# A change to a kernel

A Trainium2 kernel in Tile. Each change is traced through the code before it is run; then its result is given, and at the end why.

## The reference

~~~python
import numpy as np
def setup_inputs():
    batch, c_in, h, w, c_out, k = 16, 64, 64, 64, 64, 3
    return {
        "x": np.random.randn(batch, c_in, h, w).astype(np.float32),
        "weight": np.random.randn(c_out, c_in, k, k).astype(np.float32) * 0.1,
        "residual": np.random.randn(batch, c_out, h, w).astype(np.float32),
    }
def reference(x: np.ndarray, weight: np.ndarray, residual: np.ndarray) -> np.ndarray:
    batch, c_in, h, w = x.shape
    c_out, _, k, _ = weight.shape
    pad = k // 2
    x_pad = np.pad(x, ((0, 0), (0, 0), (pad, pad), (pad, pad)), mode='constant')
    output = np.zeros((batch, c_out, h, w), dtype=np.float32)
    for b in range(batch):
        for co in range(c_out):
            for ci in range(c_in):
                for kh in range(k):
                    for kw in range(k):
                        output[b, co] += weight[co, ci, kh, kw] * x_pad[b, ci, kh:kh+h, kw:kw+w]
    return (output + residual).astype(np.float32)
import numpy as _np_drawn
_drawn = setup_inputs
def setup_inputs():
    _np_drawn.random.seed(180759298)
    return _drawn()
~~~

## The kernel

This version passes the check below.

~~~python
from contextlib import ExitStack
import concourse.bass as bass
import concourse.tile as tile
from concourse import bass_utils, mybir
from concourse._compat import with_exitstack
from concourse.masks import make_identity
FP32 = mybir.dt.float32
BF16 = mybir.dt.bfloat16
ADD = mybir.AluOpType.add
@with_exitstack
def kernel_body(
    ctx: ExitStack,
    tc: tile.TileContext,
    x: bass.AP,
    weight: bass.AP,
    residual: bass.AP,
    out: bass.AP,
):
    nc = tc.nc
    B, C, H, W = x.shape
    CO = weight.shape[0]
    K = weight.shape[2]
    assert C == 64 and CO == 64 and K == 3 and H == 64 and W == 64 and B == 16
    NPIX = H * W
    NPAIR = B // 2
    J = H // 2
    JC = 8
    NCHUNK = J // JC
    NXR = 3
    res_bc = residual.rearrange("b c h w -> (b c) (h w)")
    out_bc = out.rearrange("b c h w -> (b c) (h w)")
    x_bc = x.rearrange("b c h w -> (b c) (h w)")
    w_flat = weight.rearrange("co ci kh kw -> co (ci kh kw)")
    pool = ctx.enter_context(tc.tile_pool(name="pool", bufs=1))
    psum = ctx.enter_context(tc.tile_pool(name="psum", bufs=2, space=bass.MemoryType.PSUM))
    ident = pool.tile([64, 64], FP32)
    ro = [pool.tile([128, NPIX], FP32, name=f"ro{p}") for p in range(NPAIR)]
    xr = [pool.tile([128, NPIX], FP32, name=f"xr{i}") for i in range(NXR)]
    xp = [pool.tile([128, J + 1, W], BF16, name=f"xp{i}") for i in range(4)]
    wdup = ro[NPAIR - 1][0:64, 0:1152].rearrange("p (d f) -> p d f", d=2)
    wl = pool.tile([128, 2, 3, 2, 64], BF16)
    def load_x(p):
        nc.sync.dma_start(out=xr[p % NXR][:, :], in_=x_bc[128 * p : 128 * p + 128, :])
    def load_ro(p):
        nc.sync.dma_start(out=ro[p][:, :], in_=res_bc[128 * p : 128 * p + 128, :])
    def pack(n):
        p, im = divmod(n, 2)
        hp = slice(64 * im, 64 * im + 64)
        x4 = xr[p % NXR].rearrange("q (j two w) -> q j two w", two=2, w=W)
        t = xp[n % 4]
        first = nc.vector.tensor_copy if n < 2 else nc.scalar.copy
        first(out=t[64:128, 0:J, :], in_=x4[hp, :, 0, :])
        nc.scalar.copy(out=t[0:64, 1 : J + 1, :], in_=x4[hp, :, 1, :])
    def convolve(n):
        t = xp[n % 4]
        ps = psum.tile([128, NCHUNK, JC, W], FP32, name="ps")
        order = [(1, 0), (1, 1), (0, 0), (0, 1), (2, 0), (2, 1)]
        for i, (kw, d) in enumerate(order):
            xlo, xhi = max(0, 1 - kw), min(W, W + 1 - kw)
            for c in range(NCHUNK):
                j0 = JC * c
                nc.tensor.matmul(
                    out=ps[:, c, :, xlo:xhi],
                    lhsT=wl[:, d, kw, :, :].rearrange("q r c -> q (r c)"),
                    rhs=t[:, j0 + d : j0 + d + JC, xlo + kw - 1 : xhi + kw - 1],
                    start=i == 0,
                    stop=i == len(order) - 1,
                    skip_group_check=True,
                )
        return ps
    def add(n, ps):
        p, im = divmod(n, 2)
        hp = slice(64 * im, 64 * im + 64)
        o4 = ro[p].rearrange("q (j two w) -> q j two w", two=2, w=W)
        psj = ps.rearrange("q c j w -> q (c j) w")
        for par in range(2):
            nc.vector.tensor_tensor(
                out=o4[hp, :, par, :], in0=psj[64 * par : 64 * par + 64, :, :], in1=o4[hp, :, par, :], op=ADD
            )
    def store(p):
        nc.sync.dma_start(out=out_bc[128 * p : 128 * p + 128, :], in_=ro[p][:, :])
    with tc.manual_schedule():
        nc.gpsimd.dma_start(out=wdup[:, 0, :], in_=w_flat[:, :])
        make_identity(nc, ident[:, :])
        for p in range(NXR):
            load_x(p)
            load_ro(p)
        for t in xp:
            nc.vector.memset(t[0:64, 0, :], 0.0)
            nc.vector.memset(t[64:128, J, :], 0.0)
        nc.vector.memset(wl[0:64, 0, :, 1, :], 0.0)
        nc.vector.memset(wl[64:128, 1, :, 0, :], 0.0)
        nc.vector.tensor_copy(out=wdup[:, 1, :], in_=wdup[:, 0, :])
        wdup3 = wdup.rearrange("p d (ci t) -> p (d ci) t", t=9)
        tp = psum.tile([128, NCHUNK, JC, W], FP32, name="ps")
        for t in range(9):
            nc.tensor.transpose(out=tp[:, t // 8, t % 8, :], in_=wdup3[:, :, t], identity=ident[:, :])
        tpf = tp.rearrange("p c j w -> p (c j) w")
        for half, d, par, kh in (
            (0, 0, 0, 0),
            (1, 0, 0, 1),
            (1, 0, 1, 0),
            (0, 1, 0, 2),
            (0, 1, 1, 1),
            (1, 1, 1, 2),
        ):
            hp = slice(64 * half, 64 * half + 64)
            nc.vector.tensor_copy(out=wl[hp, d, :, par, :], in_=tpf[hp, 3 * kh : 3 * kh + 3, :])
        pack(0)
        pack(1)
        for n in range(B):
            ps = convolve(n)
            if n + 2 < B:
                pack(n + 2)
            p, im = divmod(n, 2)
            if im == 0 and p + NXR < NPAIR:
                load_x(p + NXR)
                load_ro(p + NXR)
            add(n, ps)
            if n >= 9 and n % 2 == 1:
                store((n - 9) // 2)
        for p in range((B - 9) // 2 + 1, NPAIR):
            store(p)
_INS = ['x', 'weight', 'residual']
_OUTS = [((16, 64, 64, 64), 'float32')]
def kernel(**inputs):
    import numpy as _np
    import concourse.bacc as _bacc
    import concourse.tile as _tile
    from concourse import mybir as _mybir
    from concourse.bass_utils import run_bass_kernel_spmd as _run
    nc = _bacc.Bacc("TRN2", target_bir_lowering=False, num_devices=1)
    arrays, args = {}, []
    for name in _INS:
        a = _np.ascontiguousarray(inputs[name])
        if a.dtype.kind in "iu":
            a = a.astype(_np.int64)
        arrays[f"in_{name}_dram"] = a
        args.append(nc.dram_tensor(f"in_{name}_dram", a.shape, _mybir.dt.from_np(a.dtype), kind="ExternalInput").ap())
    for i, (shape, dtype) in enumerate(_OUTS):
        dt = _mybir.dt.from_np(_np.dtype(dtype))
        args.append(nc.dram_tensor(f"out_{i}_dram", shape, dt, kind="ExternalOutput").ap())
    with _tile.TileContext(nc) as tc:
        kernel_body(tc, *args)
    r = _run(nc, [arrays], core_ids=[0])
    got = tuple(r.results[0][f"out_{i}_dram"] for i in range(len(_OUTS)))
    return got[0]
~~~

## The check

Each version is built for the chip and then run in the instruction-level simulator with its race detector on. The run must end, and the outputs must be finite and agree with the reference within bounds. A version can fail by a data race, a semaphore race, a deadlock, NaN or inf, wrong values, a read of memory that it has not written, or a refusal by the build. The simulator fills memory that was never written with NaN and refuses most reads of bytes that still belong to an earlier tile. Tile gives a tile its slot at its first write; tiles of one tag take their slots in the order in which the code first writes them, while other ready work may be reordered; a deadlock over slots is found when the kernel is built. The race detector takes semaphore waits and drains, with what follows from them, as order. Queue order serves between TensorE's matmuls and transposes, except in the row-tile case below; on another engine it does not order a compute instruction's write after an earlier compute instruction's read, whatever the distance. It also counts as data races, when nothing orders them, two engines on one PSUM bank and 32-partition quadrant, reads included; two matmuls from different row tiles of one tiling mode into one bank and quadrant; and two Pool instructions in which different Q7 cores both read or both write the same 16 partitions, the cores being counted from each operand's start partition. A wait on an engine's compute instruction covers its earlier compute instructions. Most reads of SBUF or PSUM bytes last written under another tensor's name are refused, padding included.

## Change 1, to the kernel above

~~~diff
--- before.py
+++ after.py
@@ -7,6 +7,7 @@
 FP32 = mybir.dt.float32
 BF16 = mybir.dt.bfloat16
 ADD = mybir.AluOpType.add
+PE = mybir.EngineType.PE
 @with_exitstack
 def kernel_body(
     ctx: ExitStack,
@@ -27,100 +28,133 @@
     JC = 8
     NCHUNK = J // JC
     NXR = 3
+    NXP = 4
     res_bc = residual.rearrange("b c h w -> (b c) (h w)")
     out_bc = out.rearrange("b c h w -> (b c) (h w)")
     x_bc = x.rearrange("b c h w -> (b c) (h w)")
     w_flat = weight.rearrange("co ci kh kw -> co (ci kh kw)")
     pool = ctx.enter_context(tc.tile_pool(name="pool", bufs=1))
-    psum = ctx.enter_context(tc.tile_pool(name="psum", bufs=2, space=bass.MemoryType.PSUM))
+    psum = ctx.enter_context(tc.tile_pool(name="psum", bufs=1, space=bass.MemoryType.PSUM))
     ident = pool.tile([64, 64], FP32)
     ro = [pool.tile([128, NPIX], FP32, name=f"ro{p}") for p in range(NPAIR)]
     xr = [pool.tile([128, NPIX], FP32, name=f"xr{i}") for i in range(NXR)]
-    xp = [pool.tile([128, J + 1, W], BF16, name=f"xp{i}") for i in range(4)]
+    xp = [pool.tile([128, J + 1, W], BF16, name=f"xp{i}") for i in range(NXP)]
     wdup = ro[NPAIR - 1][0:64, 0:1152].rearrange("p (d f) -> p d f", d=2)
     wl = pool.tile([128, 2, 3, 2, 64], BF16)
+    ps = [psum.tile([128, NCHUNK, JC, W], FP32, name=f"ps{i}") for i in range(2)]
+    sem = lambda name: tc.alloc_semaphore(name)
+    s_w = sem("s_w")
+    s_x = [sem(f"s_x{p}") for p in range(NPAIR)]
+    s_r = [sem(f"s_r{p}") for p in range(NPAIR)]
+    s_out = sem("s_out")
+    s_id = sem("s_id")
+    s_wt = sem("s_wt")
+    s_pack = sem("s_pack")
+    s_bank = sem("s_bank")
+    s_conv = sem("s_conv")
+    s_add = sem("s_add")
     def load_x(p):
-        nc.sync.dma_start(out=xr[p % NXR][:, :], in_=x_bc[128 * p : 128 * p + 128, :])
+        nc.sync.dma_start(out=xr[p % NXR][:, :], in_=x_bc[128 * p : 128 * p + 128, :]).then_inc(s_x[p], 16)
     def load_ro(p):
-        nc.sync.dma_start(out=ro[p][:, :], in_=res_bc[128 * p : 128 * p + 128, :])
-    def pack(n):
-        p, im = divmod(n, 2)
-        hp = slice(64 * im, 64 * im + 64)
-        x4 = xr[p % NXR].rearrange("q (j two w) -> q j two w", two=2, w=W)
-        t = xp[n % 4]
-        first = nc.vector.tensor_copy if n < 2 else nc.scalar.copy
-        first(out=t[64:128, 0:J, :], in_=x4[hp, :, 0, :])
-        nc.scalar.copy(out=t[0:64, 1 : J + 1, :], in_=x4[hp, :, 1, :])
-    def convolve(n):
-        t = xp[n % 4]
-        ps = psum.tile([128, NCHUNK, JC, W], FP32, name="ps")
-        order = [(1, 0), (1, 1), (0, 0), (0, 1), (2, 0), (2, 1)]
-        for i, (kw, d) in enumerate(order):
-            xlo, xhi = max(0, 1 - kw), min(W, W + 1 - kw)
-            for c in range(NCHUNK):
-                j0 = JC * c
-                nc.tensor.matmul(
-                    out=ps[:, c, :, xlo:xhi],
-                    lhsT=wl[:, d, kw, :, :].rearrange("q r c -> q (r c)"),
-                    rhs=t[:, j0 + d : j0 + d + JC, xlo + kw - 1 : xhi + kw - 1],
-                    start=i == 0,
-                    stop=i == len(order) - 1,
-                    skip_group_check=True,
-                )
-        return ps
-    def add(n, ps):
-        p, im = divmod(n, 2)
-        hp = slice(64 * im, 64 * im + 64)
-        o4 = ro[p].rearrange("q (j two w) -> q j two w", two=2, w=W)
-        psj = ps.rearrange("q c j w -> q (c j) w")
-        for par in range(2):
-            nc.vector.tensor_tensor(
-                out=o4[hp, :, par, :], in0=psj[64 * par : 64 * par + 64, :, :], in1=o4[hp, :, par, :], op=ADD
+        nc.sync.dma_start(out=ro[p][:, :], in_=res_bc[128 * p : 128 * p + 128, :]).then_inc(s_r[p], 16)
+    def matmul(out_, lhsT, rhs, start, stop, ldweights):
+        e = nc.tensor
+        if ldweights:
+            return e.matmul(out=out_, lhsT=lhsT, rhs=rhs, start=start, stop=stop, skip_group_check=True)
+        return e.add_instruction(
+            mybir.InstMatmult(
+                name=nc.get_next_instruction_name(),
+                engine=PE,
+                ins=[e.lower_ap(rhs), e.lower_ap(lhsT)],
+                outs=[e.lower_ap(out_)],
+                start_tensor_calc=start,
+                stop_tensor_calc=stop,
+                tile_size=(128, 128),
+                tile_position=(0, 0),
+                bass_skip_group_check=True,
+                ldweights=False,
             )
-    def store(p):
-        nc.sync.dma_start(out=out_bc[128 * p : 128 * p + 128, :], in_=ro[p][:, :])
-    with tc.manual_schedule():
-        nc.gpsimd.dma_start(out=wdup[:, 0, :], in_=w_flat[:, :])
+        )
+    with tc.tile_critical(no_gpsimd_drain=True):
+        for p in range(NPAIR):
+            if p >= NXR:
+                nc.sync.wait_ge(s_conv, 2 * (p - NXR) + 2)
+            load_x(p)
+            if p == NPAIR - 1:
+                nc.sync.wait_ge(s_wt, 2)
+            load_ro(p)
+        for p in range(NPAIR):
+            nc.sync.wait_ge(s_add, 2 * p + 2)
+            nc.sync.dma_start(out=out_bc[128 * p : 128 * p + 128, :], in_=ro[p][:, :]).then_inc(s_out, 16)
+        nc.sync.wait_ge(s_out, 16 * NPAIR)
         make_identity(nc, ident[:, :])
-        for p in range(NXR):
-            load_x(p)
-            load_ro(p)
+        nc.gpsimd.sem_inc(s_id, 1)
+        nc.scalar.dma_start(out=wdup[:, 0, :], in_=w_flat[:, :]).then_inc(s_w, 16)
+        for n in range(B):
+            p, im = divmod(n, 2)
+            hp = slice(64 * im, 64 * im + 64)
+            x4 = xr[p % NXR].rearrange("q (j two w) -> q j two w", two=2, w=W)
+            t = xp[n % NXP]
+            if im == 0:
+                nc.scalar.wait_ge(s_x[p], 16)
+            if n >= NXP:
+                nc.scalar.wait_ge(s_conv, n - NXP + 1)
+            nc.scalar.copy(out=t[64:128, 0:J, :], in_=x4[hp, :, 0, :])
+            nc.scalar.copy(out=t[0:64, 1 : J + 1, :], in_=x4[hp, :, 1, :]).then_inc(s_pack, 1)
         for t in xp:
             nc.vector.memset(t[0:64, 0, :], 0.0)
             nc.vector.memset(t[64:128, J, :], 0.0)
         nc.vector.memset(wl[0:64, 0, :, 1, :], 0.0)
         nc.vector.memset(wl[64:128, 1, :, 0, :], 0.0)
-        nc.vector.tensor_copy(out=wdup[:, 1, :], in_=wdup[:, 0, :])
+        nc.vector.wait_ge(s_w, 16)
+        nc.vector.tensor_copy(out=wdup[:, 1, :], in_=wdup[:, 0, :]).then_inc(s_wt, 1)
+        nc.vector.wait_ge(s_wt, 2)
+        tpf = ps[0].rearrange("p c j w -> p (c j) w")
+        blocks = ((0, 0, 0, 0), (1, 0, 0, 1), (1, 0, 1, 0), (0, 1, 0, 2), (0, 1, 1, 1), (1, 1, 1, 2))
+        for half, d, par, kh in blocks:
+            hp = slice(64 * half, 64 * half + 64)
+            i = nc.vector.tensor_copy(out=wl[hp, d, :, par, :], in_=tpf[hp, 3 * kh : 3 * kh + 3, :])
+        i.then_inc(s_bank, 2)
+        for n in range(B):
+            p, im = divmod(n, 2)
+            hp = slice(64 * im, 64 * im + 64)
+            o4 = ro[p].rearrange("q (j two w) -> q j two w", two=2, w=W)
+            psj = ps[n % 2].rearrange("q c j w -> q (c j) w")
+            if im == 0:
+                nc.vector.wait_ge(s_r[p], 16)
+            nc.vector.wait_ge(s_conv, n + 1)
+            for par in range(2):
+                i = nc.vector.tensor_tensor(
+                    out=o4[hp, :, par, :], in0=psj[64 * par : 64 * par + 64, :, :], in1=o4[hp, :, par, :], op=ADD
+                )
+                if par == 0:
+                    i0 = i
+            i0.then_inc(s_add, 1)
+            i.then_inc(s_bank, 1)
+        nc.tensor.wait_ge(s_id, 1)
+        nc.tensor.wait_ge(s_wt, 1)
         wdup3 = wdup.rearrange("p d (ci t) -> p (d ci) t", t=9)
-        tp = psum.tile([128, NCHUNK, JC, W], FP32, name="ps")
         for t in range(9):
-            nc.tensor.transpose(out=tp[:, t // 8, t % 8, :], in_=wdup3[:, :, t], identity=ident[:, :])
-        tpf = tp.rearrange("p c j w -> p (c j) w")
-        for half, d, par, kh in (
-            (0, 0, 0, 0),
-            (1, 0, 0, 1),
-            (1, 0, 1, 0),
-            (0, 1, 0, 2),
-            (0, 1, 1, 1),
-            (1, 1, 1, 2),
-        ):
-            hp = slice(64 * half, 64 * half + 64)
-            nc.vector.tensor_copy(out=wl[hp, d, :, par, :], in_=tpf[hp, 3 * kh : 3 * kh + 3, :])
-        pack(0)
-        pack(1)
-        for n in range(B):
-            ps = convolve(n)
-            if n + 2 < B:
-                pack(n + 2)
-            p, im = divmod(n, 2)
-            if im == 0 and p + NXR < NPAIR:
-                load_x(p + NXR)
-                load_ro(p + NXR)
-            add(n, ps)
-            if n >= 9 and n % 2 == 1:
-                store((n - 9) // 2)
-        for p in range((B - 9) // 2 + 1, NPAIR):
-            store(p)
+            i = nc.tensor.transpose(out=ps[0][:, t // 8, t % 8, :], in_=wdup3[:, :, t], identity=ident[:, :])
+        i.then_inc(s_wt, 1)
+        with nc.Fori(0, B // NXP, 1, engines=[PE]):
+            for n in range(NXP):
+                nc.tensor.wait_ge(s_bank, 1).then_inc(s_bank, -1)
+                nc.tensor.wait_ge(s_pack, 1).then_inc(s_pack, -1)
+                order = [(1, 0), (1, 1), (0, 0), (0, 1), (2, 0), (2, 1)]
+                for i, (kw, d) in enumerate(order):
+                    xlo, xhi = max(0, 1 - kw), min(W, W + 1 - kw)
+                    for c in range(NCHUNK):
+                        j0 = JC * c
+                        m = matmul(
+                            ps[n % 2][:, c, :, xlo:xhi],
+                            wl[:, d, kw, :, :].rearrange("q r c -> q (r c)"),
+                            xp[n][:, j0 + d : j0 + d + JC, xlo + kw - 1 : xhi + kw - 1],
+                            i == 0,
+                            i == len(order) - 1,
+                            c == 0,
+                        )
+                m.then_inc(s_conv, 1)
 _INS = ['x', 'weight', 'residual']
 _OUTS = [((16, 64, 64, 64), 'float32')]
 def kernel(**inputs):
~~~

### Trace

1. The diff in order.
 - `PE`, `NXP = 4`: names only; `xp` still has four buffers.
 - `psum` goes to `bufs=1`, with two named tiles `ps0` and `ps1`, four banks each.
 - New semaphores: `s_w`, `s_x[p]`, `s_r[p]`, `s_out`, `s_id`, `s_wt`, `s_pack`, `s_bank`, `s_conv`, `s_add`.
 - `load_x`/`load_ro` gain increments of 16; `pack`, `convolve`, `add` and `store` are inlined.
 - `matmul` builds an instruction with `ldweights=False` for `c > 0`.
 - `manual_schedule` becomes `tile_critical(no_gpsimd_drain=True)`, with hand-written waits.
 - Sync issues all loads, then all stores; the weight DMA moves to the scalar queue; all packing is on ScalarE; VectorE does memsets, weight copies and adds; TensorE runs a `Fori` of 4 trips.

2. Space. `ps0` and `ps1` take 4 × 2 KiB each, 16 KiB per partition, exactly eight banks. The SBUF tiles are unchanged in shape and number. It fits.

3. Weight path. The scalar DMA writes `wdup[:, 0, :]` and adds 16 to `s_w`. VectorE waits 16, copies to `wdup[:, 1, :]`, and raises `s_wt` to 1. TensorE waits `s_wt` 1, runs nine transposes, and the last raises `s_wt` to 2. VectorE's `wait_ge(s_wt, 2)` then precedes the reads of `tpf`. `wdup` lies in `ro[7]`: does `load_ro(7)` overwrite it early? Sync's `wait_ge(s_wt, 2)` stands before it, and 2 implies that both the copy and the transposes have finished. Closed.

4. Identity. `nc.gpsimd.sem_inc(s_id, 1)` follows `make_identity`. The Trainium skill's PSUM page states that an increment on a sequencer-only instruction is no completion signal. How `sem_inc` is lowered is not printed, so whether the transposes can read `ident` early stays open. If it is a fault, it is of the unordered-access kind.

5. Input path. For p = 3, sync waits `s_conv` ≥ 2 before reloading `xr[0]`. Convolutions 0 and 1 follow packs 0 and 1 through `s_pack`, so ScalarE's reads of `xr[0]` are over. For p = 7 the wait is 10, covering packs 8 and 9 on `xr[1]`. ScalarE waits `s_x[p]` at each even n. For n = 4 it waits `s_conv` ≥ 1, so conv 0 has finished reading `xp[0]`; for n = 15 it waits 12, so conv 11 has finished with `xp[3]`. Closed.

6. Padding rows and weights. VectorE's memsets of `xp` and its writes of `wl` precede `i.then_inc(s_bank, 2)` on the last weight copy. A wait on that instruction covers the earlier ones. ScalarE writes `t[64:128, 0:J]` and `t[0:64, 1:J+1]`, disjoint from the memset rows. The two `wl` memset blocks and the six copied blocks together fill `wl`. Closed.

7. Counting semaphores. `s_bank` starts at +2; conv 0 and conv 1 take one each. Conv 2 needs the increment on `par == 1` of add 0, so `ps[0]` has been read whole by then. Conv 15 needs add 13. Increments come from one engine only, in order, and TensorE alone decrements. `s_pack` is the same from ScalarE: 16 up, 16 down. No wait is ambiguous over which engine meets it. The trip count is 4 × 4 = 16.

8. Matmuls. For each `(kw, d)`, `c == 0` loads weights and the next three chunks reuse the same `lhsT`. `i == 0` is `kw = 1`, full width 64, and each chunk fills its own bank with `start`; later `kw` 0 and 2 write narrower columns onto set bits. Values agree with the earlier version. `m.then_inc(s_conv, 1)` is on the last matmul, and the skill's TensorE page has matmuls complete in program order.

9. Adds. For pair p, `s_r[p]` is awaited at the even n, then `s_conv` ≥ n + 1. Two instructions follow: `par = 0` writes even rows of `ro[p]`, `par = 1` the odd rows. The increments differ: `i0.then_inc(s_add, 1)` sits on `par = 0`, and `i.then_inc(s_bank, 1)` on `par = 1`.

10. Does the store then wait for the odd rows? Sync runs `wait_ge(s_add, 2 * p + 2)` and reads all of `ro[p]`.
 - p = 0: `s_add` ≥ 2 means `par = 0` of n = 1 is done. The odd rows of n = 1, partitions 64 to 127, come from the next VectorE instruction. Sync, however, has already passed `wait_ge(s_conv, 10)` before load 7. Conv 9 consumed the tenth unit of `s_bank`, which is 2 plus adds 0 to 7. So stores p = 0 to 3 are ordered by that route.
 - p = 4: the wait is 10, met by `par = 0` of n = 9. The `par = 1` write of n = 9 raises only `s_bank`, whose consumer is conv 11. Sync's last `s_conv` wait was 10, so it learns nothing of that write.
 - p = 7: the wait is 16, met by `par = 0` of n = 15. The `par = 1` write to `ro[7][64:128]`, odd rows, raises `s_bank` to a value that nobody waits on.

11. Could anything else order it? A wait covers the earlier instructions of the engine, and `par = 1` is the later one. `s_r`, `s_x` and `s_out` say nothing of VectorE. No drain stands between. The DMA read of `ro[4]` to `ro[7]` is therefore unordered with a VectorE write of the same bytes.

12. Hang check. Sync's loads do not wait on `s_add`, and adds do not wait on stores. Load 7 needs `s_conv` 10, which needs data only up to pair 4. The final `wait_ge(s_out, 128)` equals 8 × 16. No cycle.

13. Weighing. The unordered pair in steps 10 and 11 holds on every schedule for p = 4 to 7, because no chain of waits joins the two accesses. If the stale bytes won, the odd rows would lack the convolution, but the detector meets the race itself. The open point of step 4 would be the same class. The forecast is a data race between the output store and the second add of each late pair.

Verdict before the run: it fails with a data race (chance of passing: 4 in 100).

### Result

The version failed with a data race.

~~~text
RaceCondition: Single-core race (core 0)
READ(ident_61) without proper synchronization with prior op WRITE(ident_61) which is Pool instruction #5, but this READ is only synchronized with Pool instructions through #4.
Prior Instruction I-121 :  PL Memset out=[dt.float32@ident_61_set:[[64, 64], [1, 64]]] mode=Const constant=0 
Current Instruction I-122 :  PL TensorScalarAffineSelect out=[dt.float32@ident_61_set:[[64, 64], [1, 64]]] in=[R[Pool_val_1065353216_123], dt.float32@ident_61_set:[[64, 64], [1, 64]]] base=0 pattern=[[-1, 64]] channel_multiplier=1 compare_op=AluOpType.not_equal fill_value=nan 
~~~

## Trying a fix

The READ is by I-122, Pool's TensorScalarAffineSelect on `ident_61`. The prior WRITE is I-121, Pool instruction #5, a Memset of the same [64, 64] tile; the read is synchronized only through #4. Both instructions come from `make_identity(nc, ident[:, :])`. The change put that call under `tc.tile_critical(no_gpsimd_drain=True)`, where waits are handwritten, and none can be written between two instructions inside a helper. Step 4 doubted only the later transposes. The repair must order the pair: calling the helper before the critical section lets Tile supply that wait and order the section's use of `ident`. Another release that comes too early is mended too: `s_add` rises on `par == 0`, before the odd-row write. Each store should wait for the next image's first add, the last store for a final increment.

~~~diff
--- before.py
+++ after.py
@@ -76,4 +76,5 @@
             )
         )
+    make_identity(nc, ident[:, :])
     with tc.tile_critical(no_gpsimd_drain=True):
         for p in range(NPAIR):
@@ -85,8 +86,7 @@
             load_ro(p)
         for p in range(NPAIR):
-            nc.sync.wait_ge(s_add, 2 * p + 2)
+            nc.sync.wait_ge(s_add, 2 * p + 3)
             nc.sync.dma_start(out=out_bc[128 * p : 128 * p + 128, :], in_=ro[p][:, :]).then_inc(s_out, 16)
         nc.sync.wait_ge(s_out, 16 * NPAIR)
-        make_identity(nc, ident[:, :])
         nc.gpsimd.sem_inc(s_id, 1)
         nc.scalar.dma_start(out=wdup[:, 0, :], in_=w_flat[:, :]).then_inc(s_w, 16)
@@ -131,5 +131,5 @@
                     i0 = i
             i0.then_inc(s_add, 1)
-            i.then_inc(s_bank, 1)
+            i.then_inc(s_bank if n < B - 1 else s_add, 1)
         nc.tensor.wait_ge(s_id, 1)
         nc.tensor.wait_ge(s_wt, 1)
~~~

Tile orders the Memset before the select and the section's use of `ident` after both. `s_add` ends at 17: sixteen first adds plus the last second add, matching `2 * 7 + 3`. Earlier targets name the next image's first add, which covers the odd rows. `s_bank` receives 17 and 16 are taken, so no convolution starves. The main risks are how Tile joins outside work to the section, and a fault in the loop hidden until now. Chance of passing: 72 in 100.

The patched version passed the check.

The pass confirms the three hunks together; none was run alone, and the patched version was not run on a chip. The Pool pair is cured: Tile now orders it. The store race was never reported, so that part of the patch rests on the count. Stores 3 to 6 now also wait for an add of the next pair, while the targets of stores 0 to 2 are already met by what the wait before load 7 implies. The identity is no longer built inside the section. The body of `make_identity` is not printed, but no other line of the kernel writes `ident`.

## Why change 1 failed

The deciding rule is the check's: the detector takes semaphore waits and drains as order. Before the change, `tc.manual_schedule()` carried no hand-written semaphore, and Tile supplied the wait.

On a chip, the Trainium skill's GPSIMD page says stale reads occur when a different core wrote the partitions. Here both operands are the same 64 partitions from the same start, so each core rereads its own share; whether that is harmed is not settled there.

The trace in hindsight. The outcome was reached by a wrong cause: steps 10, 11 and 13 blamed the output store, while the reported pair is on `ident`. Step 4 looked at `make_identity` but asked only about TensorE's read.

Step 13, "the detector meets the race itself", is false as to this run. Step 10's store fault for p = 4 to 7 recounts correctly and is a likely second race, not run to its own report. The patched version lacks it: `2 * p + 3` asks for one increment more, past the second half of the pair's last add, and for p = 7 the last add itself supplies it. Step 4's doubt about `sem_inc` loses its weight there, since the identity is written before the section and Tile orders the section's use of it; how `sem_inc` signals stays unsettled.

To carry over. When a helper such as `make_identity` moves from Tile's own synchronization into a `tile_critical` block, expand it and check that each compute instruction which reads or writes what an earlier one wrote, or writes what an earlier one read, is ordered after it by a semaphore wait or a drain; among compute instructions, only between TensorE's own matmuls and transposes does queue order serve, the row-tile case apart.
